# A change to a kernel

A Trainium2 kernel in Tile. Each change is traced through the code before it is run; then its result is given, and at the end why.

## The inputs

From the reference program:

~~~python
D_MODEL = 2048
BATCH = 1
SEQ = 512
DEPTH = 1
CHUNK = 64
D_MIX = D_MODEL
D_HGRN = D_MIX // 2
HGRN_HEAD_DIM = 128
HGRN_HEADS = D_HGRN // HGRN_HEAD_DIM
D_SSM = D_MIX - D_HGRN
SSM_HEAD_DIM = 64
SSM_HEADS = D_SSM // SSM_HEAD_DIM
SSM_GROUPS = 4
SSM_HPG = SSM_HEADS // SSM_GROUPS
SSM_STATE = 128
SSM_CONV = 4
SSM_CONV_DIM = D_SSM + 2 * SSM_GROUPS * SSM_STATE
D_IN_PROJ = 4 * D_HGRN + D_SSM + SSM_CONV_DIM + SSM_HEADS
D_FF = 5632
FFN_CONV = 3
N_MOD = 6
EPS = 1e-6
DT_MIN = 1e-3
DT_MAX = 1e-1
A_MIN = 1.0
A_MAX = 16.0
kernel_name = 'hybrid_hgrn2_ssd_convffn_adaln'
_first_inputs = setup_inputs
_narrow_inputs = setup_inputs
~~~

The reference program's inputs, by name, type and shape:

~~~text
x: float32 [1, 512, 2048]
c: float32 [1, 2048]
w_mod: float32 [1, 2048, 12288]
b_mod: float32 [1, 12288]
norm1_w: float32 [1, 2048]
w_in: float32 [1, 2048, 7184]
hgrn_lb: float32 [2, 1024]
hgrn_gnorm_w: float32 [1, 1024]
ssd_conv_w: float32 [1, 4, 2048]
ssd_conv_b: float32 [1, 2048]
ssd_dt_bias: float32 [1, 16]
ssd_a_log: float32 [1, 16]
ssd_d: float32 [1, 16]
ssd_norm_w: float32 [1, 1024]
w_out: float32 [1, 2048, 2048]
norm2_w: float32 [1, 2048]
ffn_w_up: float32 [1, 2048, 11264]
ffn_conv_w: float32 [1, 3, 11264]
ffn_conv_b: float32 [1, 11264]
ffn_w_down: float32 [1, 5632, 2048]
final_norm_w: float32 [2048]
~~~

## The kernel

This version passes the check below. Parts that the changes do not touch are left out, as marked.

~~~python
from contextlib import ExitStack
import concourse.bass as bass
from concourse import mybir
from concourse._compat import with_exitstack
from concourse.masks import make_identity
F32 = mybir.dt.float32
F32R = mybir.dt.float32r
I8 = mybir.dt.int8
AF = mybir.ActivationFunctionType
ALU = mybir.AluOpType
PSUM = bass.MemoryType.PSUM
P = 128
S = 512
NT = S // P
D = 2048
KT = D // P
DH = 1024
HEADS = 8
GROUPS = 4
HPG = 4
HD = 64
DFF = 5632
NF = DFF // P
EPS = 1e-6
C_Q, C_F, C_V, C_G, C_Z, C_X, C_B, C_C, C_DT = 0, 1024, 2048, 3072, 4096, 5120, 6144, 6656, 7168
SEGMENTS = ((0, 0, 2), (1, 0, 4), (0, 2, 6), (1, 4, 8), (0, 6, 12), (1, 8, 16), (0, 12, 16))
LEVELS = (1, 2, 4, 8, 16, 32, 64)
@with_exitstack
def hybrid_block_kernel(
# ... lines 30 to 34 left out
):
# ... lines 36 to 38 left out
    wmod, win, wout, wup, wdn = w_mod[0], w_in[0], w_out[0], ffn_w_up[0], ffn_w_down[0]
    cst = ctx.enter_context(tc.tile_pool(name="cst", bufs=1))
    big = ctx.enter_context(tc.tile_pool(name="big", bufs=15))
    wst = ctx.enter_context(tc.tile_pool(name="wst", bufs=3))
    modp = ctx.enter_context(tc.tile_pool(name="modp", bufs=3))
    tmp = ctx.enter_context(tc.tile_pool(name="tmp", bufs=10))
    sml = ctx.enter_context(tc.tile_pool(name="sml", bufs=3))
    psa = ctx.enter_context(tc.tile_pool(name="psa", bufs=6, space=PSUM))
    psm = ctx.enter_context(tc.tile_pool(name="psm", bufs=2, space=PSUM))
    uid = [0]
    def nm(s):
        uid[0] += 1
        return f"{s}_{uid[0]}"
    def E(dtype=F32, name="e"):
        return big.tile([P, 2048], dtype, tag="e", name=nm(name))
    def T(name="t", dtype=F32):
        return tmp.tile([P, 512], dtype, tag="t", name=nm(name))
    def ACC(name="acc"):
        return psa.tile([P, 512], F32, tag="acc", name=nm(name))
    def MIS(name="mis"):
        return psm.tile([P, 512], F32, tag="mis", name=nm(name))
    def SM(cols, name="s"):
        return sml.tile([P, cols], F32, tag=f"s{cols}", name=nm(name))
    def CT(shape, name, dtype=F32):
        return cst.tile(shape, dtype, tag=name, name=name)
    V, A, G, PE = nc.vector, nc.scalar, nc.gpsimd, nc.tensor
    def bc(ap, shape):
        return ap.unsqueeze(len(ap.shape)).broadcast_to(shape)
    ident = CT([P, P], "ident")
# ... lines 68 to 74 left out
    V.tensor_copy(out=tri64, in_=tri)
# ... lines 76 to 81 left out
    V.tensor_copy(out=l1m[0:64, 0:64], in_=suf[0:64, 0:64])
    V.tensor_scalar(out=l1m[64:128, 64:128], in0=tri[64:128, 64:128], scalar1=-1.0, scalar2=None, op0=ALU.mult)
# ... lines 84 to 86 left out
    one8 = tmp.tile([P, 256], I8, tag="t", name="one8")
    V.memset(one8, 1)
    for h in LEVELS:
        nb = P // (2 * h)
        m = CT([P, 256], f"lm{h}", I8)
        G.affine_select(out=m, in_=one8, pattern=[[0, 4], [-2 * h, nb], [0, h]], base=0,
                        channel_multiplier=1, compare_op=ALU.is_ge, fill=0.0)
        G.affine_select(out=m, in_=m, pattern=[[0, 4], [2 * h, nb], [0, h]], base=h - 1,
                        channel_multiplier=-1, compare_op=ALU.is_ge, fill=0.0)
        lmask[h] = m
    def vec_t(parts, name):
        rows = T(name + "r")
        n = sum(k for _, k in parts)
        r = 0
        for ap, k in parts:
            nc.scalar.dma_start(out=rows[r:r + k, 0:P], in_=ap)
            r += k
        ps = MIS()
        PE.transpose(out=ps[:, 0:n], in_=rows[0:n, 0:P], identity=ident[0:n, 0:n])
        t = CT([P, n], name)
        V.tensor_copy(out=t, in_=ps[:, 0:n])
        return t
    def r1(ap):
        return ap.rearrange("o (r p) -> (o r) p", p=P)
    def r2(ap):
        return ap.rearrange("o w (r p) -> (o w r) p", p=P)
    cT = vec_t([(r1(c), KT)], "cT")
    csig = SM(KT)
    A.activation(out=csig, in_=cT, func=AF.Sigmoid)
    V.tensor_tensor(out=cT, in0=cT, in1=csig, op=ALU.mult)
    p1 = vec_t([(r1(b_mod), 96), (r1(norm1_w), 16), (r1(norm2_w), 16)], "p1")
    bT, n1T, n2T = p1[:, 0:96], p1[:, 96:112], p1[:, 112:128]
    p2 = vec_t([(r1(hgrn_gnorm_w), 8), (r1(ssd_norm_w), 8), (r2(ssd_conv_w), 64), (r1(ssd_conv_b), 16),
                (hgrn_lb.rearrange("l (r p) -> (l r) p", p=P), 16)], "p2")
    gnT, snT, cwT, cbT = p2[:, 0:8], p2[:, 8:16], p2[:, 16:80], p2[:, 80:96]
    lb0, lb1 = p2[:, 96:104], p2[:, 104:112]
    lmx = SM(8)
    V.tensor_tensor(out=lmx, in0=lb0, in1=lb1, op=ALU.max)
    lbT, omlT = CT([P, 8], "lbT"), CT([P, 8], "omlT")
    le0, le1 = SM(8), SM(8)
    V.tensor_tensor(out=le0, in0=lb0, in1=lmx, op=ALU.subtract)
    V.tensor_tensor(out=le1, in0=lb1, in1=lmx, op=ALU.subtract)
    A.activation(out=le0, in_=le0, func=AF.Exp)
    A.activation(out=le1, in_=le1, func=AF.Exp)
    V.tensor_tensor(out=le1, in0=le1, in1=le0, op=ALU.add)
    V.reciprocal(out=le1, in_=le1)
    V.tensor_tensor(out=lbT, in0=le0, in1=le1, op=ALU.mult)
    V.tensor_scalar(out=omlT, in0=lbT, scalar1=-1.0, scalar2=1.0, op0=ALU.mult, op1=ALU.add)
    dtb = CT([16, 1], "dtb")
    nc.scalar.dma_start(out=dtb, in_=ssd_dt_bias.rearrange("o h -> h o"))
    an = CT([16, 1], "an")
    nc.scalar.dma_start(out=an, in_=ssd_a_log.rearrange("o h -> h o"))
    A.activation(out=an, in_=an, func=AF.Exp)
    V.tensor_scalar(out=an, in0=an, scalar1=-1.0, scalar2=None, op0=ALU.mult)
    dskip = CT([P, 16], "dskip")
    nc.scalar.dma_start(out=dskip, in_=ssd_d[0].partition_broadcast(P))
    def wchunk(dram, k0, nk, pieces):
        raw = wst.tile([P, 2, 512], F32, tag="raw", name=nm("raw"))
        hi = wst.tile([P, 2, 512], F32R, tag="hi", name=nm("whi"), bufs=2)
        lo = wst.tile([P, 2, 512], F32R, tag="lo", name=nm("wlo"), bufs=2)
        o = w = 0
        parts = []
        for c0, n in pieces:
            nc.sync.dma_start(
                out=raw[:, 0:nk, o:o + n],
                in_=dram[k0 * P:(k0 + nk) * P, c0:c0 + n].rearrange("(k p) n -> p k n", p=P))
            if n < P:
                shp = [P, nk, P // n, n]
                parts.append((hi[:, 0:nk, o:o + P].rearrange("p k (r n) -> p k r n", n=n),
                              lo[:, 0:nk, o:o + P].rearrange("p k (r n) -> p k r n", n=n),
                              raw[:, 0:nk, o:o + n].unsqueeze(2).broadcast_to(shp)))
            else:
                w = o + n
            o += n
        if w:
            parts.insert(0, (hi[:, 0:nk, 0:w], lo[:, 0:nk, 0:w], raw[:, 0:nk, 0:w]))
        with tc.high_priority(offset=600):
            for h_, l_, r_ in parts:
                A.copy(out=h_, in_=r_)
                V.tensor_tensor(out=l_, in0=r_, in1=h_.bitcast(F32), op=ALU.subtract)
        return hi, lo
    def mm3(ps, lh, ll, rh, rl, first, last):
        PE.matmul(out=ps, lhsT=lh, rhs=rh, start=first, stop=False)
        PE.matmul(out=ps, lhsT=lh, rhs=rl, start=False, stop=False)
        PE.matmul(out=ps, lhsT=ll, rhs=rh, start=False, stop=last)
    def mod_acc(u):
        acc = modp.tile([P, 512], F32, tag="macc", name=nm("macc"), bufs=2)[:, 0:256]
        for q in range(4):
            m = modp.tile([P, 4, 256], F32, tag="m", name=nm("m"))
            nc.sync.dma_start(out=m, in_=wmod[q * 512:(q + 1) * 512, u * 256:(u + 1) * 256].rearrange(
                "(k p) n -> p k n", p=P))
            for k in range(4):
                kt = 4 * q + k
                if kt == 0:
                    V.tensor_scalar(out=acc, in0=m[:, k, :], scalar1=cT[:, kt:kt + 1], scalar2=None, op0=ALU.mult)
                else:
                    V.scalar_tensor_tensor(out=acc, in0=m[:, k, :], scalar=cT[:, kt:kt + 1], in1=acc,
                                           op0=ALU.mult, op1=ALU.add)
        return acc
    modT = CT([P, 64], "modT")
    MCOL = {0: 0, 1: 16, 3: 32, 4: 48}
    def mod_col(part, j2):
        acc = mod_acc(part * 8 + j2)
        ps = MIS()
        for i in range(2):
            PE.matmul(out=ps[:, i:i + 1], lhsT=acc[:, i * P:(i + 1) * P], rhs=ones[:, 0:1], start=True, stop=True)
        k = 2 * j2
        o = MCOL[part] + k
        V.tensor_tensor(out=modT[:, o:o + 2], in0=ps[:, 0:2], in1=bT[:, part * 16 + k:part * 16 + k + 2], op=ALU.add)
        if part in (1, 4):
            nT = n1T if part == 1 else n2T
            V.scalar_tensor_tensor(out=modT[:, o:o + 2], in0=modT[:, o:o + 2], scalar=1.0, in1=nT[:, k:k + 2],
                                   op0=ALU.add, op1=ALU.mult)
    def mod_pair(j2):
        acc = modp.tile([P, 512], F32, tag="macc", name=nm("macc"), bufs=2)
        for q in range(8):
            m = modp.tile([P, 2, 512], F32, tag="m", name=nm("m"))
            for i, part in enumerate((1, 0)):
                c0 = part * D + j2 * 256
                nc.sync.dma_start(out=m[:, :, i * 256:(i + 1) * 256],
                                  in_=wmod[q * 256:(q + 1) * 256, c0:c0 + 256].rearrange("(k p) n -> p k n", p=P))
            for k in range(2):
                kt = 2 * q + k
                if kt == 0:
                    V.tensor_scalar(out=acc, in0=m[:, k, :], scalar1=cT[:, kt:kt + 1], scalar2=None, op0=ALU.mult)
                else:
                    V.scalar_tensor_tensor(out=acc, in0=m[:, k, :], scalar=cT[:, kt:kt + 1], in1=acc,
                                           op0=ALU.mult, op1=ALU.add)
        ps = MIS()
        for i in range(4):
            PE.matmul(out=ps[:, i:i + 1], lhsT=acc[:, i * P:(i + 1) * P], rhs=ones[:, 0:1], start=True, stop=True)
        k = 2 * j2
        V.tensor_tensor(out=modT[:, 16 + k:18 + k], in0=ps[:, 0:2], in1=bT[:, 16 + k:18 + k], op=ALU.add)
        V.scalar_tensor_tensor(out=modT[:, 16 + k:18 + k], in0=modT[:, 16 + k:18 + k], scalar=1.0,
                               in1=n1T[:, k:k + 2], op0=ALU.add, op1=ALU.mult)
        V.tensor_tensor(out=modT[:, k:k + 2], in0=ps[:, 2:4], in1=bT[:, k:k + 2], op=ALU.add)
    gates = {}
    def gate_tile(part):
        g = modp.tile([P, 2048], F32, tag="gate", name=nm("gate"), bufs=1)
        nc.scalar.dma_start(out=g, in_=b_mod[0, part * D:(part + 1) * D].partition_broadcast(P))
        gates[part] = g
    def mod_row(part, j2):
        acc = mod_acc(part * 8 + j2)
        ps = MIS()
        PE.matmul(out=ps[:, 0:256], lhsT=ones, rhs=acc, start=True, stop=True)
        g = gates[part][:, j2 * 256:(j2 + 1) * 256]
        V.tensor_tensor(out=g, in0=g, in1=ps[:, 0:256], op=ALU.add)
    def rstd_of(ssq, n, width):
        ms = SM(n, "ms")
        V.tensor_scalar(out=ms, in0=ssq, scalar1=1.0 / width, scalar2=EPS, op0=ALU.mult, op1=ALU.add)
        r = SM(n, "rstd")
        G.tensor_tensor(out=r, in0=ms, in1=expo[:, 0:n], op=ALU.pow)
        return r
    def rstd_bcast(rs):
        ps = MIS()
        for t in range(NT):
            PE.matmul(out=ps[:, t * P:(t + 1) * P], lhsT=rs[:, t:t + 1].broadcast_to([P, P]), rhs=ident,
                      start=True, stop=True)
        b = T("rstdb")
        A.copy(out=b, in_=ps)
        return b
    def transposed_one(src, dst, q, t, evac):
        ps = MIS()
        for j in range(4):
            PE.transpose(out=ps[:, j * P:(j + 1) * P], in_=src[:, (4 * q + j) * P:(4 * q + j + 1) * P], identity=ident)
        o = dst.rearrange("p (j s) -> p j s", j=4)[:, :, t * P:(t + 1) * P]
        i = ps.rearrange("p (j s) -> p j s", j=4)
        if evac % 2:
            A.copy(out=o, in_=i)
        else:
            V.tensor_copy(out=o, in_=i)
    def transposed(src_tiles, dst, q, evac):
        for t in range(NT):
            transposed_one(src_tiles[t], dst, q, t, t + evac)
    def modulate(src, kt, rb, a, sh, hi, lo):
        t = T("hm")
        V.scalar_tensor_tensor(out=t, in0=src, scalar=a, in1=rb, op0=ALU.mult, op1=ALU.mult)
        A.activation(out=hi, in_=t, func=AF.Identity, bias=sh)
        V.scalar_tensor_tensor(out=lo, in0=t, scalar=sh, in1=hi.bitcast(F32), op0=ALU.add, op1=ALU.subtract)
    xs_ = []
    for t in range(NT):
        xt = E(name="x")
        nc.sync.dma_start(out=xt, in_=xd[t * P:(t + 1) * P, :])
        xs_.append(xt)
    xT = [E(name="xT") for _ in range(4)]
    for t in range(NT):
        pq = SM(4, "pq")
        for j in range(4):
            junk = T("junk")
            A.activation(out=junk, in_=xs_[t][:, j * 512:(j + 1) * 512], func=AF.Square, accum_out=pq[:, j:j + 1])
        sq = SM(1, "sq")
        V.tensor_reduce(out=sq, in_=pq, op=ALU.add, axis=mybir.AxisListType.X)
        r = rstd_of(sq, 1, D)
        V.tensor_scalar(out=xs_[t], in0=xs_[t], scalar1=r, scalar2=None, op0=ALU.mult)
        for q in range(4):
            transposed_one(xs_[t], xT[q], q, t, q + t)
    hhi = [None] * KT
    hlo = [None] * KT
    htiles = {}
    def h_slot(kt):
        q, j = divmod(kt, 4)
        if j == 0:
            htiles[q] = (E(F32R, "hhi"), E(F32R, "hlo"))
        hi, lo = htiles[q]
        hhi[kt], hlo[kt] = hi[:, j * 512:(j + 1) * 512], lo[:, j * 512:(j + 1) * 512]
    def make_h1(kt):
        h_slot(kt)
        t = T("hm")
        src = xT[kt // 4][:, (kt % 4) * 512:(kt % 4 + 1) * 512]
        A.activation(out=t, in_=src, func=AF.Identity, scale=modT[:, 16 + kt:17 + kt], bias=modT[:, kt:kt + 1])
        A.copy(out=hhi[kt], in_=t)
        V.tensor_tensor(out=hlo[kt], in0=t, in1=hhi[kt].bitcast(F32), op=ALU.subtract)
    def make_h2(kt, src, rb):
        h_slot(kt)
        modulate(src, kt, rb, modT[:, 48 + kt:49 + kt], modT[:, 32 + kt:33 + kt], hhi[kt], hlo[kt])
    ytile = []
    def yv(t):
        return ytile[t // 2].rearrange("p (t f) -> p t f", t=2)[:, t % 2, :]
    xbc = {}
    def ssd_block(ps, g, which):
        ch = {0: 2 * g, 1: 2 * g + 1, 2: 8 + g, 3: 12 + g}[which]
        y = T("cy")
        A.activation(out=y, in_=ps, func=AF.Identity, scale=cwT[:, 48 + ch:49 + ch], bias=cbT[:, ch:ch + 1])
        for k in (1, 2, 3):
            V.scalar_tensor_tensor(out=y[:, k:], in0=ps[:, :S - k], scalar=cwT[:, (3 - k) * 16 + ch:(3 - k) * 16 + ch + 1],
                                   in1=y[:, k:], op0=ALU.mult, op1=ALU.add)
        sg = T("csg")
        A.activation(out=sg, in_=y, func=AF.Sigmoid)
        V.tensor_tensor(out=xbc[g][:, which, :], in0=y, in1=sg, op=ALU.mult)
# ... lines 316 to 318 left out
    e3 = CT([P, 3, 64], "e3")
    def ssd_dt(ps):
        n = 16
        xb, r, e, z, z2, p = (T(s) for s in ("xb", "re", "en", "zz", "z2", "pp"))
        xb, r, e, z, z2, p = (t[0:n, :] for t in (xb, r, e, z, z2, p))
        A.activation(out=xb, in_=ps[0:n, :], func=AF.Identity, bias=dtb)
        V.scalar_tensor_tensor(out=e, in0=xb, scalar=-1.0, in1=xb, op0=ALU.mult, op1=ALU.min)
        A.activation(out=e, in_=e, func=AF.Exp)
        V.tensor_scalar(out=z, in0=e, scalar1=2.0, scalar2=None, op0=ALU.add)
        V.reciprocal(out=z, in_=z)
        V.tensor_tensor(out=z, in0=z, in1=e, op=ALU.mult)
        V.tensor_tensor(out=z2, in0=z, in1=z, op=ALU.mult)
        V.tensor_scalar(out=p, in0=z2, scalar1=1.0 / 19, scalar2=None, op0=ALU.mult)
        for k in (17, 15, 13, 11, 9, 7, 5, 3):
            V.scalar_tensor_tensor(out=p, in0=p, scalar=1.0 / k, in1=z2, op0=ALU.add, op1=ALU.mult)
        V.scalar_tensor_tensor(out=p, in0=p, scalar=1.0, in1=z, op0=ALU.add, op1=ALU.mult)
        V.tensor_scalar(out=r, in0=xb, scalar1=0.0, scalar2=None, op0=ALU.max)
        V.scalar_tensor_tensor(out=r, in0=p, scalar=2.0, in1=r, op0=ALU.mult, op1=ALU.add)
        V.tensor_scalar(out=xb, in0=r, scalar1=an, scalar2=None, op0=ALU.mult)
        pt = MIS()
        for t in range(NT):
            PE.transpose(out=pt[:, t * 16:(t + 1) * 16], in_=r[:, t * P:(t + 1) * P], identity=ident[0:16, 0:16])
            PE.transpose(out=pt[:, 64 + t * 16:64 + (t + 1) * 16], in_=xb[:, t * P:(t + 1) * P], identity=ident[0:16, 0:16])
        V.tensor_copy(out=dtt, in_=pt[:, 0:64])
        V.tensor_copy(out=dta, in_=pt[:, 64:128])
        pc = MIS()
        for i, m in enumerate((tri, suf, ones, tri64, l1m)):
            PE.matmul(out=pc[:, i * 64:(i + 1) * 64], lhsT=m, rhs=dta, start=True, stop=True)
        A.activation(out=e3.rearrange("p a b -> p (a b)"), in_=pc[:, 0:192], func=AF.Exp)
        V.tensor_scalar(out=negb[:, :, :, 0].rearrange("p h c -> p c h"),
                        in0=pc[:, 192:256].rearrange("p (c h) -> p c h", h=16),
                        scalar1=-1.0, scalar2=None, op0=ALU.mult)
        V.tensor_copy(out=negb[:, :, :, 1].rearrange("p h c -> p c h"),
                      in_=pc[:, 256:320].rearrange("p (c h) -> p c h", h=16))
    def ssd_mix(g):
# ... lines 354 to 357 left out
        dt3 = dtt.rearrange("p (c h) -> p c h", h=16)
        hs = slice(4 * g, 4 * g + 4)
        if not ytile:
            ytile.extend([E(name="y"), E(name="y")])
        ea = E(name="xdt")
        xdt = ea[:, 0:1024].rearrange("p (c f) -> p c f", c=4)
        xdec = ea[:, 1024:2048].rearrange("p (c f) -> p c f", c=4)
        bt = T("bt").rearrange("p (c n) -> p c n", c=4)
        cbm = T("cbm").rearrange("p (c t) -> p c t", c=4)
        mt = E(name="mm").rearrange("p (h c t) -> p h c t", h=4, c=4)
        for cp in range(2):
            ps = MIS()
            for cc in range(2):
# ... lines 371 to 385 left out
        ps = MIS()
        for t in range(NT):
            PE.transpose(out=ps[:, t * P:(t + 1) * P], in_=xb[:, 2, t * P:(t + 1) * P], identity=ident)
        A.copy(out=bt, in_=ps.rearrange("p (c f) -> p c f", c=4))
        ps = MIS()
# ... lines 391 to 393 left out
        V.tensor_tensor(out=cbm, in0=ps.rearrange("p (c t) -> p c t", c=4),
                        in1=tri.unsqueeze(1).broadcast_to([P, 4, P]), op=ALU.mult)
        for h in range(4):
            hh = 4 * g + h
            ps = MIS()
            for cch in range(4):
                PE.matmul(out=ps[:, cch * P:(cch + 1) * P],
                          lhsT=dta[:, cch * 16 + hh:cch * 16 + hh + 1].broadcast_to([P, P]), rhs=tri64,
                          start=True, stop=True)
            m = mt[:, h, :, :].rearrange("p c (b t) -> p (c b) t", b=2)
            V.tensor_tensor(out=m, in0=ps.rearrange("p (a t) -> p a t", a=8),
                            in1=bc(negb[:, hh, :, :].rearrange("p c b -> p (c b)"), [P, 8, 64]), op=ALU.add)
            mf = mt[:, h, :, :].rearrange("p c t -> p (c t)")
            V.tensor_scalar(out=mf, in0=mf, scalar1=0.0, scalar2=None, op0=ALU.min)
            A.activation(out=mf, in_=mf, func=AF.Exp)
            V.tensor_tensor(out=mf, in0=mf, in1=cbm.rearrange("p c t -> p (c t)"), op=ALU.mult)
        hprev = None
        for cch in range(4):
            ps = MIS()
            for h in range(4):
                PE.matmul(out=ps[:, h * HD:(h + 1) * HD], lhsT=mt[:, h, cch, :],
                          rhs=xdt[:, cch, h * HD:(h + 1) * HD], start=True, stop=True)
            if cch > 0:
                PE.matmul(out=ps[:, 256:512], lhsT=xb[:, 3, cch * P:(cch + 1) * P], rhs=hprev, start=True, stop=True)
            yo = yv(cch)[:, g * 256:(g + 1) * 256]
            if cch > 0:
# ... lines 420 to 438 left out
    vtiles = {}
    orstd = CT([P, 8, 4], "orstd")
    def ov(t):
        return otile[t // 2].rearrange("p (t f) -> p t f", t=2)[:, t % 2, :]
    def hgrn_f(ps, h):
        f, k = T("F"), T("K")
        A.activation(out=f, in_=ps, func=AF.Sigmoid)
        V.tensor_scalar(out=f, in0=f, scalar1=omlT[:, h:h + 1], scalar2=lbT[:, h:h + 1], op0=ALU.mult, op1=ALU.add)
        A.activation(out=k, in_=ps, func=AF.Sigmoid, scale=-1.0)
        V.tensor_scalar(out=k, in0=k, scalar1=omlT[:, h:h + 1], scalar2=None, op0=ALU.mult)
        return f, k
    def hgrn_q(ps):
        q = T("q")
        A.activation(out=q, in_=ps, func=AF.Sigmoid)
        V.tensor_tensor(out=q, in0=q, in1=ps, op=ALU.mult)
        return q
    def hgrn_mix(h, f, k, q):
        vt = vtiles[h // 4].rearrange("p (c n) -> p c n", c=4)[:, :, (h % 4) * P:(h % 4 + 1) * P]
        att = T("att")
        ps = MIS()
        for cch in range(4):
            sl = slice(cch * P, (cch + 1) * P)
            PE.matmul(out=ps[:, sl], lhsT=k[:, sl], rhs=q[:, sl], start=True, stop=True)
        V.tensor_tensor(out=att.rearrange("p (c t) -> p c t", c=4), in0=ps.rearrange("p (c t) -> p c t", c=4),
                        in1=ident.unsqueeze(1).broadcast_to([P, 4, P]), op=ALU.mult)
        qd = T("Q")
        V.tensor_tensor(out=qd, in0=q, in1=f, op=ALU.mult)
        tt = T("T")
        tcur, toff = f, 0
        for lv in LEVELS:
            nb = S // (2 * lv)
            ps = MIS()
            npc = P // (2 * lv)
# ... lines 472 to 477 left out
            V.copy_predicated(out=av, mask=lmask[lv].rearrange("p (b j) -> p b j", j=lv),
                              data=ps[:, 0:256].rearrange("p (b j) -> p b j", j=lv))
            tv = tcur.rearrange("p (b two) -> p b two", two=2)
            V.tensor_tensor(out=qv[:, :, 1, :], in0=qv[:, :, 1, :], in1=bc(tv[:, :, 0], [P, nb, lv]), op=ALU.mult)
            V.tensor_tensor(out=kv[:, :, 0, :], in0=kv[:, :, 0, :], in1=bc(tv[:, :, 1], [P, nb, lv]), op=ALU.mult)
            tn = tt[:, toff:toff + nb]
            toff += nb
            V.tensor_tensor(out=tn, in0=tv[:, :, 0], in1=tv[:, :, 1], op=ALU.mult)
            tcur = tn
        kt_ = T("Kt")
        ps = MIS()
        for cch in range(4):
            PE.transpose(out=ps[:, cch * P:(cch + 1) * P], in_=k[:, cch * P:(cch + 1) * P], identity=ident)
        A.copy(out=kt_, in_=ps)
        po = MIS()
        st = None
        for cch in range(4):
# ... lines 495 to 509 left out
        for cch in range(4):
# ... lines 511 to 515 left out
        V.tensor_copy(out=orstd[:, h, :], in_=r)
    def feat_group(pieces, blocks, chunk_src=win, kts=range(0, KT, 2), accs=None, span=(0, KT)):
        accs = accs or [ACC() for _ in blocks]
        for k0 in kts:
            hi, lo = wchunk(chunk_src, k0, 2, pieces)
            for kk in range(2):
                kt = k0 + kk
                for a_, b_ in zip(accs, blocks):
                    lh, ll = hi[:, kk, b_], lo[:, kk, b_]
                    mm3(a_, lh, ll, hhi[kt], hlo[kt], kt == span[0], kt == span[1] - 1)
        return accs
    def tok_group(dram, c0, lhi, llo, order):
        accs = [ACC() for _ in range(NT)]
        n = len(order)
        for i in range(0, n, 2):
            hi, lo = wchunk(dram, order[i], 2, [(c0, 512)])
            for kk in range(2):
                kt = order[i] + kk
                for t in range(NT):
                    ts = slice(t * P, (t + 1) * P)
                    mm3(accs[t], lhi[kt][:, ts], llo[kt][:, ts], hi[:, kk, :], lo[:, kk, :],
                        i + kk == 0, i + kk == n - 1)
        return accs
    def bl(i):
        return slice(i * P, (i + 1) * P)
    sets = {
        0: [([(C_X, 256), (C_B, P), (C_C, P)], [(0, 0), (0, 1), (0, 2), (0, 3)]),
            ([(C_X + 256, 256)], [(1, 0), (1, 1)])],
        1: [([(C_X + 512, 256), (C_B + 2 * P, P), (C_C + 2 * P, P)], [(2, 0), (2, 1), (2, 2), (2, 3)]),
            ([(C_B + P, P), (C_C + P, P)], [(1, 2), (1, 3)])],
    }
    for g in range(3):
        xbc[g] = E(name="xbc").rearrange("p (b s) -> p b s", b=4)
    seen = set()
    have = 0
    for st, k0, k1 in SEGMENTS:
        accs = [[ACC() for _ in b] for _, b in sets[st]]
        for ka in range(k0, k1, 2):
            if ka == have:
                mod_pair(ka // 2)
                make_h1(ka)
                make_h1(ka + 1)
                have += 2
            for (pieces, blocks), ac in zip(sets[st], accs):
                feat_group(pieces, [bl(i) for i in range(len(blocks))], kts=[ka], accs=ac, span=(k0, k1))
        for (_, blocks), ac in zip(sets[st], accs):
            for (g, w), a_ in zip(blocks, ac):
                d_ = xbc[g][:, w, :]
                if st not in seen:
                    A.copy(out=d_, in_=a_)
                else:
                    V.tensor_tensor(out=d_, in0=d_, in1=a_, op=ALU.add)
                if k1 == KT:
                    ssd_block(d_, g, w)
        seen.add(st)
    gate_tile(2)
    todo = [(2, j) for j in range(8)] + [(4, j) for j in range(8)] + [(3, j) for j in range(8)]
    def background(n):
        for _ in range(n):
            if todo:
                part, j = todo.pop(0)
                (mod_row if part in (2, 5) else mod_col)(part, j)
    accs = feat_group([(C_DT, 16)], [bl(0)])
    ssd_dt(accs[0])
    accs = feat_group([(C_X + 768, 256), (C_B + 3 * P, P), (C_C + 3 * P, P)], [bl(i) for i in range(4)])
    ssd_mix(0)
    xbc[3] = E(name="xbc").rearrange("p (b s) -> p b s", b=4)
    for i in range(4):
        ssd_block(accs[i], 3, i)
    background(1)
    ssd_mix(1)
    pend = [lambda: ssd_mix(2), lambda: ssd_mix(3)]
    def flush(n=99):
        while pend and n:
            pend.pop(0)()
            n -= 1
    otile.extend([E(name="o"), E(name="o")])
    for grp in range(2):
        accs = tok_group(win, C_V + 512 * grp, hhi, hlo, list(range(KT)))
        vt = E(name="v")
        vtiles[grp] = vt
        for t in range(NT):
            A.copy(out=vt[:, t * 512:(t + 1) * 512], in_=accs[t])
        flush(1)
        background(2)
        for pr in range(2):
            h0 = 4 * grp + 2 * pr
            accs = feat_group([(C_F + P * h0, 256), (C_Q + P * h0, 256)], [bl(i) for i in range(4)])
            fk = [hgrn_f(accs[i], h0 + i) for i in range(2)]
            q = [hgrn_q(accs[2 + i]) for i in range(2)]
            for i in range(2):
                pend.append(lambda h=h0 + i, a=fk[i], b=q[i]: hgrn_mix(h, a[0], a[1], b))
            flush()
            background(2)
    for j in range(2):
        accs = tok_group(win, C_Z + 512 * j, hhi, hlo, list(range(KT)))
        ysq = SM(8, "ysq")
        for t in range(NT):
# ... lines 614 to 622 left out
        for t in range(NT):
            yo = yv(t)[:, j * 512:(j + 1) * 512]
            for i in range(2):
                V.tensor_scalar(out=yo[:, i * 256:(i + 1) * 256], in0=yo[:, i * 256:(i + 1) * 256],
                                scalar1=r[:, 2 * t + i:2 * t + i + 1], scalar2=None, op0=ALU.mult)
        background(2)
    for j in range(2):
        accs = tok_group(win, C_G + 512 * j, hhi, hlo, list(range(KT)))
        for t in range(NT):
            sg = T("gs")
# ... lines 633 to 642 left out
    def make_mix(kt):
        q, j = divmod(kt, 4)
        if q not in mt_:
            mt_[q] = (E(F32R, "mhi"), E(F32R, "mlo"))
        hi, lo = mt_[q][0][:, j * 512:(j + 1) * 512], mt_[q][1][:, j * 512:(j + 1) * 512]
        mhi[kt], mlo[kt] = hi, lo
        src, col, w = (ov, kt, gnT[:, kt:kt + 1]) if kt < 8 else (yv, kt - 8, snT[:, kt - 8:kt - 7])
        ps = MIS()
        for t in range(NT):
            PE.transpose(out=ps[:, t * P:(t + 1) * P], in_=src(t)[:, col * P:(col + 1) * P], identity=ident)
        A.activation(out=hi, in_=ps, func=AF.Copy, scale=w)
        V.scalar_tensor_tensor(out=lo, in0=ps, scalar=w, in1=hi.bitcast(F32), op0=ALU.mult, op1=ALU.subtract)
# ... lines 655 to 662 left out
    x1T = []
    ssq2 = CT([P, 4, 4], "ssq2")
    for q in range(4):
        accs = tok_group(wout, q * 512, mhi, mlo, order)
        cs = slice(q * 512, (q + 1) * 512)
        for t in range(NT):
            m = T("g1")
            V.tensor_tensor(out=m, in0=accs[t], in1=gates[2][:, cs], op=ALU.mult)
            V.tensor_tensor(out=x1[t][:, cs], in0=x1[t][:, cs], in1=m, op=ALU.add)
            A.activation(out=m, in_=x1[t][:, cs], func=AF.Square, accum_out=ssq2[:, t, q:q + 1])
        x1T.append(E(name="x1T"))
        transposed(x1, x1T[q], q, q)
        background(2)
    background(99)
    ssqs = SM(4, "ssq")
    V.tensor_reduce(out=ssqs, in_=ssq2, op=ALU.add, axis=mybir.AxisListType.X)
# ... lines 679 to 685 left out
        rows = T("fr")
        nc.scalar.dma_start(out=rows[0:2 * NF, 0:P], in_=fw[i * 2 * NF:(i + 1) * 2 * NF, :])
        ps = MIS()
        PE.transpose(out=ps[:, 0:2 * NF], in_=rows[0:2 * NF, 0:P], identity=ident[0:2 * NF, 0:2 * NF])
        V.tensor_copy(out=fcw[:, i * 2 * NF:(i + 1) * 2 * NF], in_=ps[:, 0:2 * NF])
    rows = T("fr")
    nc.scalar.dma_start(out=rows[0:2 * NF, 0:P], in_=r1(ffn_conv_b))
    ps = MIS()
    PE.transpose(out=ps[:, 0:2 * NF], in_=rows[0:2 * NF, 0:P], identity=ident[0:2 * NF, 0:2 * NF])
    V.tensor_copy(out=fcb, in_=ps[:, 0:2 * NF])
    gate_tile(5)
    todo.extend((5, j) for j in range(8))
    ahi, alo = [None] * NF, [None] * NF
    def conv3(ps, ch):
        y = T("fy")
        A.activation(out=y, in_=ps, func=AF.Identity, scale=fcw[:, 4 * NF + ch:4 * NF + ch + 1], bias=fcb[:, ch:ch + 1])
        V.scalar_tensor_tensor(out=y[:, 1:], in0=ps[:, :S - 1], scalar=fcw[:, 2 * NF + ch:2 * NF + ch + 1], in1=y[:, 1:],
                               op0=ALU.mult, op1=ALU.add)
        V.scalar_tensor_tensor(out=y[:, 2:], in0=ps[:, :S - 2], scalar=fcw[:, ch:ch + 1], in1=y[:, 2:],
                               op0=ALU.mult, op1=ALU.add)
        return y
    def up(u):
        f0 = 2 * u
        accs = feat_group([(f0 * P, 256), (DFF + f0 * P, 256)], [bl(0), bl(2), bl(1), bl(3)], chunk_src=wup)
        unit = E(F32R, "act")
        for i in range(2):
            f = f0 + i
            yg = conv3(accs[2 * i], f)
            yv_ = conv3(accs[2 * i + 1], NF + f)
            A.activation(out=yg, in_=yg, func=AF.Silu)
            V.tensor_tensor(out=yg, in0=yg, in1=yv_, op=ALU.mult)
            ahi[f], alo[f] = unit[:, i * 512:(i + 1) * 512], unit[:, 1024 + i * 512:1024 + (i + 1) * 512]
            A.copy(out=ahi[f], in_=yg)
            V.tensor_tensor(out=alo[f], in0=yg, in1=ahi[f].bitcast(F32), op=ALU.subtract)
    ssq3 = CT([P, 4, 4], "ssq3")
    def down(p, last):
        for q in range(4):
            accs = tok_group(wdn, q * 512, ahi, alo, list(range(4 * p, 4 * p + 4)))
            cs = slice(q * 512, (q + 1) * 512)
            for t in range(NT):
                m = T("g2")
                V.tensor_tensor(out=m, in0=accs[t], in1=gates[5][:, cs], op=ALU.mult)
                V.tensor_tensor(out=x1[t][:, cs], in0=x1[t][:, cs], in1=m, op=ALU.add)
                if last:
                    A.activation(out=m, in_=x1[t][:, cs], func=AF.Square, accum_out=ssq3[:, t, q:q + 1])
    NP = NF // 4
# ... lines 732 to 746 left out
    V.tensor_reduce(out=ssqs, in_=ssq3, op=ALU.add, axis=mybir.AxisListType.X)
# ... lines 748 to 754 left out
_INS = ['x', 'c', 'w_mod', 'b_mod', 'norm1_w', 'w_in', 'hgrn_lb', 'hgrn_gnorm_w', 'ssd_conv_w', 'ssd_conv_b',
        'ssd_dt_bias', 'ssd_a_log', 'ssd_d', 'ssd_norm_w', 'w_out', 'norm2_w', 'ffn_w_up', 'ffn_conv_w',
        'ffn_conv_b', 'ffn_w_down', 'final_norm_w']
_OUTS = [((1, 512, 2048), 'float32')]
def kernel(**inputs):
# ... lines 760 to 765 left out
    for name in _INS:
        a = _np.ascontiguousarray(inputs[name])
        arrays[f"in_{name}_dram"] = a
        args.append(nc.dram_tensor(f"in_{name}_dram", a.shape, mybir.dt.from_np(a.dtype), kind="ExternalInput").ap())
    for i, (shape, dtype) in enumerate(_OUTS):
        import numpy as np
        args.append(nc.dram_tensor(f"out_{i}_dram", shape, mybir.dt.from_np(np.dtype(dtype)), kind="ExternalOutput").ap())
# ... lines 773 to 777 left out
~~~

## The check

Each version is built for the chip and then run in the instruction-level simulator with its race detector on. The run must end, and the outputs must be finite and agree with the reference within bounds. A version can fail by a data race, a semaphore race, a deadlock, NaN or inf, wrong values, a read of memory that it has not written, or a refusal by the build. The simulator fills memory that was never written with NaN and refuses most reads of bytes that still belong to an earlier tile. Tile gives a tile its slot at its first write; tiles of one tag take their slots in the order in which the code first writes them, while other ready work may be reordered; a deadlock over slots is found when the kernel is built. The race detector takes semaphore waits and drains, with what follows from them, as order. Queue order serves between TensorE's matmuls and transposes, except in the row-tile case below; on another engine it does not order a compute instruction's write after an earlier compute instruction's read, whatever the distance. It also counts as data races, when nothing orders them, two engines on one PSUM bank and 32-partition quadrant, reads included; two matmuls from different row tiles of one tiling mode into one bank and quadrant; and two Pool instructions in which different Q7 cores both read or both write the same 16 partitions, the cores being counted from each operand's start partition. A wait on an engine's compute instruction covers its earlier compute instructions. Most reads of SBUF or PSUM bytes last written under another tensor's name are refused, padding included.

## Change 1, to the kernel above

~~~diff
--- before.py
+++ after.py
@@ -23,7 +23,8 @@
 NF = DFF // P
 EPS = 1e-6
 C_Q, C_F, C_V, C_G, C_Z, C_X, C_B, C_C, C_DT = 0, 1024, 2048, 3072, 4096, 5120, 6144, 6656, 7168
-SEGMENTS = ((0, 0, 2), (1, 0, 4), (0, 2, 6), (1, 4, 8), (0, 6, 12), (1, 8, 16), (0, 12, 16))
+SEGMENTS = ((0, 0, 2), (1, 0, 2), (2, 0, 4), (1, 2, 6), (0, 2, 8), (2, 4, 10), (1, 6, 12), (0, 8, 16), (2, 10, 16),
+            (1, 12, 16))
 LEVELS = (1, 2, 4, 8, 16, 32, 64)
 @with_exitstack
 def hybrid_block_kernel(
@@ -39,8 +40,8 @@
     wmod, win, wout, wup, wdn = w_mod[0], w_in[0], w_out[0], ffn_w_up[0], ffn_w_down[0]
     cst = ctx.enter_context(tc.tile_pool(name="cst", bufs=1))
     big = ctx.enter_context(tc.tile_pool(name="big", bufs=15))
-    wst = ctx.enter_context(tc.tile_pool(name="wst", bufs=3))
-    modp = ctx.enter_context(tc.tile_pool(name="modp", bufs=3))
+    wst = ctx.enter_context(tc.tile_pool(name="wst", bufs=6))
+    modp = ctx.enter_context(tc.tile_pool(name="modp", bufs=2))
     tmp = ctx.enter_context(tc.tile_pool(name="tmp", bufs=10))
     sml = ctx.enter_context(tc.tile_pool(name="sml", bufs=3))
     psa = ctx.enter_context(tc.tile_pool(name="psa", bufs=6, space=PSUM))
@@ -49,8 +50,8 @@
     def nm(s):
         uid[0] += 1
         return f"{s}_{uid[0]}"
-    def E(dtype=F32, name="e"):
-        return big.tile([P, 2048], dtype, tag="e", name=nm(name))
+    def E(dtype=F32, name="e", tag="e"):
+        return big.tile([P, 2048], dtype, tag=tag, name=nm(name), bufs={"e": 12, "y": 2, "a": 1}[tag])
     def T(name="t", dtype=F32):
         return tmp.tile([P, 512], dtype, tag="t", name=nm(name))
     def ACC(name="acc"):
@@ -94,12 +95,12 @@
         G.affine_select(out=m, in_=m, pattern=[[0, 4], [2 * h, nb], [0, h]], base=h - 1,
                         channel_multiplier=-1, compare_op=ALU.is_ge, fill=0.0)
         lmask[h] = m
-    def vec_t(parts, name):
+    def vec_t(parts, name, q=nc.gpsimd):
         rows = T(name + "r")
         n = sum(k for _, k in parts)
         r = 0
         for ap, k in parts:
-            nc.scalar.dma_start(out=rows[r:r + k, 0:P], in_=ap)
+            q.dma_start(out=rows[r:r + k, 0:P], in_=ap)
             r += k
         ps = MIS()
         PE.transpose(out=ps[:, 0:n], in_=rows[0:n, 0:P], identity=ident[0:n, 0:n])
@@ -110,36 +111,10 @@
         return ap.rearrange("o (r p) -> (o r) p", p=P)
     def r2(ap):
         return ap.rearrange("o w (r p) -> (o w r) p", p=P)
-    cT = vec_t([(r1(c), KT)], "cT")
+    cT = vec_t([(r1(c), KT)], "cT", nc.scalar)
     csig = SM(KT)
     A.activation(out=csig, in_=cT, func=AF.Sigmoid)
     V.tensor_tensor(out=cT, in0=cT, in1=csig, op=ALU.mult)
-    p1 = vec_t([(r1(b_mod), 96), (r1(norm1_w), 16), (r1(norm2_w), 16)], "p1")
-    bT, n1T, n2T = p1[:, 0:96], p1[:, 96:112], p1[:, 112:128]
-    p2 = vec_t([(r1(hgrn_gnorm_w), 8), (r1(ssd_norm_w), 8), (r2(ssd_conv_w), 64), (r1(ssd_conv_b), 16),
-                (hgrn_lb.rearrange("l (r p) -> (l r) p", p=P), 16)], "p2")
-    gnT, snT, cwT, cbT = p2[:, 0:8], p2[:, 8:16], p2[:, 16:80], p2[:, 80:96]
-    lb0, lb1 = p2[:, 96:104], p2[:, 104:112]
-    lmx = SM(8)
-    V.tensor_tensor(out=lmx, in0=lb0, in1=lb1, op=ALU.max)
-    lbT, omlT = CT([P, 8], "lbT"), CT([P, 8], "omlT")
-    le0, le1 = SM(8), SM(8)
-    V.tensor_tensor(out=le0, in0=lb0, in1=lmx, op=ALU.subtract)
-    V.tensor_tensor(out=le1, in0=lb1, in1=lmx, op=ALU.subtract)
-    A.activation(out=le0, in_=le0, func=AF.Exp)
-    A.activation(out=le1, in_=le1, func=AF.Exp)
-    V.tensor_tensor(out=le1, in0=le1, in1=le0, op=ALU.add)
-    V.reciprocal(out=le1, in_=le1)
-    V.tensor_tensor(out=lbT, in0=le0, in1=le1, op=ALU.mult)
-    V.tensor_scalar(out=omlT, in0=lbT, scalar1=-1.0, scalar2=1.0, op0=ALU.mult, op1=ALU.add)
-    dtb = CT([16, 1], "dtb")
-    nc.scalar.dma_start(out=dtb, in_=ssd_dt_bias.rearrange("o h -> h o"))
-    an = CT([16, 1], "an")
-    nc.scalar.dma_start(out=an, in_=ssd_a_log.rearrange("o h -> h o"))
-    A.activation(out=an, in_=an, func=AF.Exp)
-    V.tensor_scalar(out=an, in0=an, scalar1=-1.0, scalar2=None, op0=ALU.mult)
-    dskip = CT([P, 16], "dskip")
-    nc.scalar.dma_start(out=dskip, in_=ssd_d[0].partition_broadcast(P))
     def wchunk(dram, k0, nk, pieces):
         raw = wst.tile([P, 2, 512], F32, tag="raw", name=nm("raw"))
         hi = wst.tile([P, 2, 512], F32R, tag="hi", name=nm("whi"), bufs=2)
@@ -170,9 +145,9 @@
         PE.matmul(out=ps, lhsT=lh, rhs=rl, start=False, stop=False)
         PE.matmul(out=ps, lhsT=ll, rhs=rh, start=False, stop=last)
     def mod_acc(u):
-        acc = modp.tile([P, 512], F32, tag="macc", name=nm("macc"), bufs=2)[:, 0:256]
+        acc = modp.tile([P, 512], F32, tag="macc", name=nm("macc"))[:, 0:256]
         for q in range(4):
-            m = modp.tile([P, 4, 256], F32, tag="m", name=nm("m"))
+            m = wst.tile([P, 4, 256], F32, tag="raw", name=nm("m"))
             nc.sync.dma_start(out=m, in_=wmod[q * 512:(q + 1) * 512, u * 256:(u + 1) * 256].rearrange(
                 "(k p) n -> p k n", p=P))
             for k in range(4):
@@ -198,9 +173,9 @@
             V.scalar_tensor_tensor(out=modT[:, o:o + 2], in0=modT[:, o:o + 2], scalar=1.0, in1=nT[:, k:k + 2],
                                    op0=ALU.add, op1=ALU.mult)
     def mod_pair(j2):
-        acc = modp.tile([P, 512], F32, tag="macc", name=nm("macc"), bufs=2)
+        acc = modp.tile([P, 512], F32, tag="macc", name=nm("macc"))
         for q in range(8):
-            m = modp.tile([P, 2, 512], F32, tag="m", name=nm("m"))
+            m = wst.tile([P, 2, 512], F32, tag="raw", name=nm("m"))
             for i, part in enumerate((1, 0)):
                 c0 = part * D + j2 * 256
                 nc.sync.dma_start(out=m[:, :, i * 256:(i + 1) * 256],
@@ -212,6 +187,7 @@
                 else:
                     V.scalar_tensor_tensor(out=acc, in0=m[:, k, :], scalar=cT[:, kt:kt + 1], in1=acc,
                                            op0=ALU.mult, op1=ALU.add)
+            yield
         ps = MIS()
         for i in range(4):
             PE.matmul(out=ps[:, i:i + 1], lhsT=acc[:, i * P:(i + 1) * P], rhs=ones[:, 0:1], start=True, stop=True)
@@ -220,6 +196,8 @@
         V.scalar_tensor_tensor(out=modT[:, 16 + k:18 + k], in0=modT[:, 16 + k:18 + k], scalar=1.0,
                                in1=n1T[:, k:k + 2], op0=ALU.add, op1=ALU.mult)
         V.tensor_tensor(out=modT[:, k:k + 2], in0=ps[:, 2:4], in1=bT[:, k:k + 2], op=ALU.add)
+        make_h1(k)
+        make_h1(k + 1)
     gates = {}
     def gate_tile(part):
         g = modp.tile([P, 2048], F32, tag="gate", name=nm("gate"), bufs=1)
@@ -268,7 +246,7 @@
         xt = E(name="x")
         nc.sync.dma_start(out=xt, in_=xd[t * P:(t + 1) * P, :])
         xs_.append(xt)
-    xT = [E(name="xT") for _ in range(4)]
+    xT = [E(name="xT", tag="a" if q == 3 else "e") for q in range(4)]
     for t in range(NT):
         pq = SM(4, "pq")
         for j in range(4):
@@ -280,6 +258,32 @@
         V.tensor_scalar(out=xs_[t], in0=xs_[t], scalar1=r, scalar2=None, op0=ALU.mult)
         for q in range(4):
             transposed_one(xs_[t], xT[q], q, t, q + t)
+    p1 = vec_t([(r1(b_mod), 96), (r1(norm1_w), 16), (r1(norm2_w), 16)], "p1")
+    bT, n1T, n2T = p1[:, 0:96], p1[:, 96:112], p1[:, 112:128]
+    p2 = vec_t([(r1(hgrn_gnorm_w), 8), (r1(ssd_norm_w), 8), (r2(ssd_conv_w), 64), (r1(ssd_conv_b), 16),
+                (hgrn_lb.rearrange("l (r p) -> (l r) p", p=P), 16)], "p2")
+    gnT, snT, cwT, cbT = p2[:, 0:8], p2[:, 8:16], p2[:, 16:80], p2[:, 80:96]
+    lb0, lb1 = p2[:, 96:104], p2[:, 104:112]
+    lmx = SM(8)
+    V.tensor_tensor(out=lmx, in0=lb0, in1=lb1, op=ALU.max)
+    lbT, omlT = CT([P, 8], "lbT"), CT([P, 8], "omlT")
+    le0, le1 = SM(8), SM(8)
+    V.tensor_tensor(out=le0, in0=lb0, in1=lmx, op=ALU.subtract)
+    V.tensor_tensor(out=le1, in0=lb1, in1=lmx, op=ALU.subtract)
+    A.activation(out=le0, in_=le0, func=AF.Exp)
+    A.activation(out=le1, in_=le1, func=AF.Exp)
+    V.tensor_tensor(out=le1, in0=le1, in1=le0, op=ALU.add)
+    V.reciprocal(out=le1, in_=le1)
+    V.tensor_tensor(out=lbT, in0=le0, in1=le1, op=ALU.mult)
+    V.tensor_scalar(out=omlT, in0=lbT, scalar1=-1.0, scalar2=1.0, op0=ALU.mult, op1=ALU.add)
+    dtb = CT([16, 1], "dtb")
+    nc.gpsimd.dma_start(out=dtb, in_=ssd_dt_bias.rearrange("o h -> h o"))
+    an = CT([16, 1], "an")
+    nc.gpsimd.dma_start(out=an, in_=ssd_a_log.rearrange("o h -> h o"))
+    A.activation(out=an, in_=an, func=AF.Exp)
+    V.tensor_scalar(out=an, in0=an, scalar1=-1.0, scalar2=None, op0=ALU.mult)
+    dskip = CT([P, 16], "dskip")
+    nc.gpsimd.dma_start(out=dskip, in_=ssd_d[0].partition_broadcast(P))
     hhi = [None] * KT
     hlo = [None] * KT
     htiles = {}
@@ -358,13 +362,13 @@
         dt3 = dtt.rearrange("p (c h) -> p c h", h=16)
         hs = slice(4 * g, 4 * g + 4)
         if not ytile:
-            ytile.extend([E(name="y"), E(name="y")])
-        ea = E(name="xdt")
+            ytile.extend([E(name="y", tag="y"), E(name="y", tag="y")])
+        ea = E(name="xdt", tag="a")
         xdt = ea[:, 0:1024].rearrange("p (c f) -> p c f", c=4)
         xdec = ea[:, 1024:2048].rearrange("p (c f) -> p c f", c=4)
         bt = T("bt").rearrange("p (c n) -> p c n", c=4)
         cbm = T("cbm").rearrange("p (c t) -> p c t", c=4)
-        mt = E(name="mm").rearrange("p (h c t) -> p h c t", h=4, c=4)
+        mt = [T("mm").rearrange("p (c t) -> p c t", c=4) for _ in range(4)]
         for cp in range(2):
             ps = MIS()
             for cc in range(2):
@@ -400,10 +404,10 @@
                 PE.matmul(out=ps[:, cch * P:(cch + 1) * P],
                           lhsT=dta[:, cch * 16 + hh:cch * 16 + hh + 1].broadcast_to([P, P]), rhs=tri64,
                           start=True, stop=True)
-            m = mt[:, h, :, :].rearrange("p c (b t) -> p (c b) t", b=2)
+            m = mt[h].rearrange("p c (b t) -> p (c b) t", b=2)
             V.tensor_tensor(out=m, in0=ps.rearrange("p (a t) -> p a t", a=8),
                             in1=bc(negb[:, hh, :, :].rearrange("p c b -> p (c b)"), [P, 8, 64]), op=ALU.add)
-            mf = mt[:, h, :, :].rearrange("p c t -> p (c t)")
+            mf = mt[h].rearrange("p c t -> p (c t)")
             V.tensor_scalar(out=mf, in0=mf, scalar1=0.0, scalar2=None, op0=ALU.min)
             A.activation(out=mf, in_=mf, func=AF.Exp)
             V.tensor_tensor(out=mf, in0=mf, in1=cbm.rearrange("p c t -> p (c t)"), op=ALU.mult)
@@ -411,7 +415,7 @@
         for cch in range(4):
             ps = MIS()
             for h in range(4):
-                PE.matmul(out=ps[:, h * HD:(h + 1) * HD], lhsT=mt[:, h, cch, :],
+                PE.matmul(out=ps[:, h * HD:(h + 1) * HD], lhsT=mt[h][:, cch, :],
                           rhs=xdt[:, cch, h * HD:(h + 1) * HD], start=True, stop=True)
             if cch > 0:
                 PE.matmul(out=ps[:, 256:512], lhsT=xb[:, 3, cch * P:(cch + 1) * P], rhs=hprev, start=True, stop=True)
@@ -440,13 +444,11 @@
     orstd = CT([P, 8, 4], "orstd")
     def ov(t):
         return otile[t // 2].rearrange("p (t f) -> p t f", t=2)[:, t % 2, :]
-    def hgrn_f(ps, h):
-        f, k = T("F"), T("K")
+    def hgrn_f(ps, h, f, k):
         A.activation(out=f, in_=ps, func=AF.Sigmoid)
         V.tensor_scalar(out=f, in0=f, scalar1=omlT[:, h:h + 1], scalar2=lbT[:, h:h + 1], op0=ALU.mult, op1=ALU.add)
         A.activation(out=k, in_=ps, func=AF.Sigmoid, scale=-1.0)
         V.tensor_scalar(out=k, in0=k, scalar1=omlT[:, h:h + 1], scalar2=None, op0=ALU.mult)
-        return f, k
     def hgrn_q(ps):
         q = T("q")
         A.activation(out=q, in_=ps, func=AF.Sigmoid)
@@ -461,10 +463,9 @@
             PE.matmul(out=ps[:, sl], lhsT=k[:, sl], rhs=q[:, sl], start=True, stop=True)
         V.tensor_tensor(out=att.rearrange("p (c t) -> p c t", c=4), in0=ps.rearrange("p (c t) -> p c t", c=4),
                         in1=ident.unsqueeze(1).broadcast_to([P, 4, P]), op=ALU.mult)
-        qd = T("Q")
+        qd = q
         V.tensor_tensor(out=qd, in0=q, in1=f, op=ALU.mult)
-        tt = T("T")
-        tcur, toff = f, 0
+        tcur = f
         for lv in LEVELS:
             nb = S // (2 * lv)
             ps = MIS()
@@ -480,10 +481,8 @@
             tv = tcur.rearrange("p (b two) -> p b two", two=2)
             V.tensor_tensor(out=qv[:, :, 1, :], in0=qv[:, :, 1, :], in1=bc(tv[:, :, 0], [P, nb, lv]), op=ALU.mult)
             V.tensor_tensor(out=kv[:, :, 0, :], in0=kv[:, :, 0, :], in1=bc(tv[:, :, 1], [P, nb, lv]), op=ALU.mult)
-            tn = tt[:, toff:toff + nb]
-            toff += nb
-            V.tensor_tensor(out=tn, in0=tv[:, :, 0], in1=tv[:, :, 1], op=ALU.mult)
-            tcur = tn
+            V.tensor_tensor(out=tv[:, :, 0], in0=tv[:, :, 0], in1=tv[:, :, 1], op=ALU.mult)
+            tcur = tv[:, :, 0]
         kt_ = T("Kt")
         ps = MIS()
         for cch in range(4):
@@ -543,48 +542,47 @@
             ([(C_X + 256, 256)], [(1, 0), (1, 1)])],
         1: [([(C_X + 512, 256), (C_B + 2 * P, P), (C_C + 2 * P, P)], [(2, 0), (2, 1), (2, 2), (2, 3)]),
             ([(C_B + P, P), (C_C + P, P)], [(1, 2), (1, 3)])],
+        2: [([(C_X + 768, 256), (C_B + 3 * P, P), (C_C + 3 * P, P)], [(3, 0), (3, 1), (3, 2), (3, 3)]),
+            ([(C_DT, 16)], [None])],
     }
-    for g in range(3):
+    for g in range(4):
         xbc[g] = E(name="xbc").rearrange("p (b s) -> p b s", b=4)
+    dtraw = T("dtraw")[0:16, :]
+    steps = [(p, q) for p in range(8) for q in range(9)]
+    gens = [mod_pair(p) for p in range(8)]
+    def advance(p, q=8):
+        while steps and steps[0] <= (p, q):
+            next(gens[steps.pop(0)[0]], None)
     seen = set()
-    have = 0
+    n_piece = 0
     for st, k0, k1 in SEGMENTS:
         accs = [[ACC() for _ in b] for _, b in sets[st]]
         for ka in range(k0, k1, 2):
-            if ka == have:
-                mod_pair(ka // 2)
-                make_h1(ka)
-                make_h1(ka + 1)
-                have += 2
+            advance(ka // 2)
             for (pieces, blocks), ac in zip(sets[st], accs):
                 feat_group(pieces, [bl(i) for i in range(len(blocks))], kts=[ka], accs=ac, span=(k0, k1))
+            n_piece += 1
+            tgt = n_piece * 3
+            advance(*divmod(9 + tgt, 9))
         for (_, blocks), ac in zip(sets[st], accs):
-            for (g, w), a_ in zip(blocks, ac):
-                d_ = xbc[g][:, w, :]
+            for b_, a_ in zip(blocks, ac):
+                src, d_ = (a_[0:16, :], dtraw) if b_ is None else (a_, xbc[b_[0]][:, b_[1], :])
                 if st not in seen:
-                    A.copy(out=d_, in_=a_)
+                    A.copy(out=d_, in_=src)
                 else:
-                    V.tensor_tensor(out=d_, in0=d_, in1=a_, op=ALU.add)
-                if k1 == KT:
-                    ssd_block(d_, g, w)
+                    V.tensor_tensor(out=d_, in0=d_, in1=src, op=ALU.add)
+                if k1 == KT and b_ is not None:
+                    ssd_block(d_, *b_)
+        if k1 == KT and st == 2:
+            ssd_dt(dtraw)
         seen.add(st)
-    gate_tile(2)
     todo = [(2, j) for j in range(8)] + [(4, j) for j in range(8)] + [(3, j) for j in range(8)]
     def background(n):
         for _ in range(n):
             if todo:
                 part, j = todo.pop(0)
                 (mod_row if part in (2, 5) else mod_col)(part, j)
-    accs = feat_group([(C_DT, 16)], [bl(0)])
-    ssd_dt(accs[0])
-    accs = feat_group([(C_X + 768, 256), (C_B + 3 * P, P), (C_C + 3 * P, P)], [bl(i) for i in range(4)])
-    ssd_mix(0)
-    xbc[3] = E(name="xbc").rearrange("p (b s) -> p b s", b=4)
-    for i in range(4):
-        ssd_block(accs[i], 3, i)
-    background(1)
-    ssd_mix(1)
-    pend = [lambda: ssd_mix(2), lambda: ssd_mix(3)]
+    pend = [lambda g=g: ssd_mix(g) for g in (0, 2, 3, 1)]
     def flush(n=99):
         while pend and n:
             pend.pop(0)()
@@ -596,17 +594,25 @@
         vtiles[grp] = vt
         for t in range(NT):
             A.copy(out=vt[:, t * 512:(t + 1) * 512], in_=accs[t])
-        flush(1)
-        background(2)
+        if grp == 0:
+            flush(2)
+        else:
+            background(1)
         for pr in range(2):
             h0 = 4 * grp + 2 * pr
             accs = feat_group([(C_F + P * h0, 256), (C_Q + P * h0, 256)], [bl(i) for i in range(4)])
-            fk = [hgrn_f(accs[i], h0 + i) for i in range(2)]
+            fkt = E(name="FK", tag="a").rearrange("p (a s) -> p a s", a=4)
+            fk = [(fkt[:, 2 * i, :], fkt[:, 2 * i + 1, :]) for i in range(2)]
+            for i in range(2):
+                hgrn_f(accs[i], h0 + i, *fk[i])
             q = [hgrn_q(accs[2 + i]) for i in range(2)]
             for i in range(2):
                 pend.append(lambda h=h0 + i, a=fk[i], b=q[i]: hgrn_mix(h, a[0], a[1], b))
             flush()
-            background(2)
+            if grp + pr > 0:
+                if not gates:
+                    gate_tile(2)
+                background(2)
     for j in range(2):
         accs = tok_group(win, C_Z + 512 * j, hhi, hlo, list(range(KT)))
         ysq = SM(8, "ysq")
@@ -625,7 +631,7 @@
             for i in range(2):
                 V.tensor_scalar(out=yo[:, i * 256:(i + 1) * 256], in0=yo[:, i * 256:(i + 1) * 256],
                                 scalar1=r[:, 2 * t + i:2 * t + i + 1], scalar2=None, op0=ALU.mult)
-        background(2)
+        background(1)
     for j in range(2):
         accs = tok_group(win, C_G + 512 * j, hhi, hlo, list(range(KT)))
         for t in range(NT):
@@ -670,7 +676,7 @@
             V.tensor_tensor(out=m, in0=accs[t], in1=gates[2][:, cs], op=ALU.mult)
             V.tensor_tensor(out=x1[t][:, cs], in0=x1[t][:, cs], in1=m, op=ALU.add)
             A.activation(out=m, in_=x1[t][:, cs], func=AF.Square, accum_out=ssq2[:, t, q:q + 1])
-        x1T.append(E(name="x1T"))
+        x1T.append(E(name="x1T", tag=("y", "y", "a", "e")[q]))
         transposed(x1, x1T[q], q, q)
         background(2)
     background(99)
@@ -707,7 +713,7 @@
     def up(u):
         f0 = 2 * u
         accs = feat_group([(f0 * P, 256), (DFF + f0 * P, 256)], [bl(0), bl(2), bl(1), bl(3)], chunk_src=wup)
-        unit = E(F32R, "act")
+        unit = E(F32R, "act", tag=("y", "y", "a")[u % 3])
         for i in range(2):
             f = f0 + i
             yg = conv3(accs[2 * i], f)
~~~

### Trace

1. Hunks in order.
- `SEGMENTS`: ten segments, now with a set 2.
- `wst` bufs 3 to 6, `modp` 3 to 2.
- `E` gains `tag`, with `bufs={"e": 12, "y": 2, "a": 1}`.
- `vec_t` takes a DMA queue; the p1/p2/dtb/an/dskip code moves below the x transposes and onto gpsimd.
- `mod_acc` and `mod_pair` take `m` from tag `raw`; `mod_pair` becomes a generator that ends in `make_h1`.
- `xT[3]` goes to tag `a`.
- `ssd_mix`: `ytile` to `y`, `ea` (xdt) to `a`, `mt` becomes four tiles of tag `t`.
- `hgrn_f` writes into given f and k; `hgrn_mix` works in place on q and f.
- Set 2, four xbc tiles, `dtraw`, and a stepper `advance`.
- `pend` starts as ssd_mix of 0, 2, 3, 1; `flush(2)` only in grp 0; `FK` is an `a` tile.
- `gate_tile(2)` is later; background counts change; x1T and act use `y` and `a`.

2. Space. big: 12 + 2 + 1 = 15 slots of 8 KiB, as before. wst `raw` grows from 3 to 6 slots of 4 KiB, +12 KiB. modp loses three `m` slots of 4 KiB, -12 KiB; `macc` stays at two slots and `gate` at one. The sum is unchanged.

3. Segment coverage. Set 0: 0-2, 2-8, 8-16. Set 1: 0-2, 2-6, 6-12, 12-16. Set 2: 0-4, 4-10, 10-16. Each covers 0..16 once. `span=(k0, k1)` gives start at k0 and stop at k1-1. Accumulators per segment: 6, 6 and 5, against 6 `psa` banks. `ACC` tiles are a bank each, so one group's `start` flag clears no other group's bits; the Trainium skill's PSUM page says a first matmul clears written-bits over its whole bank and quadrants.

4. Stepper. `steps` holds 72 pairs; each generator yields 8 times and its ninth `next` runs the tail, with default None. Trip 1: `advance(0)` finishes pair 0, so h tiles 0 and 1 exist before `feat_group` with ka=0. Then n_piece=1, tgt=3, `divmod(12, 9)` = (1, 3). Middle: n_piece=12, divmod(45, 9) = (5, 0), so pair 4 is complete. Last: n_piece=24, divmod(81, 9) = (9, 0), and nothing is left to pop. In every trip `advance(ka // 2)` completes the pair before use. `bT` and `n1T` are assigned before any generator starts. Closed.

5. Tag `e`, 12 slots, in the loop. Written: x 4, xT[0..2] 3, h q=0 2, xbc0 and xbc1 after segment 0, xbc2 after segment 1: twelve. xbc3 is the 13th and takes an x slot, free once the transposes are done. h q=1 begins at pair 2, step index 26, reached with n_piece=6; xT[0] is done after pair 1, so the live set is xT1, xT2, 4 h, 4 xbc = 10. At q=2: xT2, 6, 4 = 11. At q=3: 8 + 4 = 12, with xT[3] in `a`. This fits exactly.

6. New reads. `dtraw` is `T("dtraw")[0:16, :]`; its first segment copies into it from `a_[0:16, :]`, later ones add, and `ssd_dt(dtraw)` reads rows 0:16. Written before read. The six `T` tiles of `ssd_dt` plus `dtraw` are 7 of 10.

7. `vtiles[0]`. After the loop, 8 h and 4 xbc fill tag `e`. `vt = E(name="v")` is first written by `A.copy` before `flush(2)`. Does it hang? It waits for an xbc slot. xbc[0] is last read in `ssd_mix(0)`, which by its printed lines takes `y`, `a`, `t` and MIS tiles, no `e` tile. The accumulators that vt's copies hold are `psa` banks, which `ssd_mix` does not use in the printed lines. Other ready work may run first, so ssd_mix(0) can finish and vt receives its slot.

8. Tag `a`, one slot, by first-write order. xT[3] is first, released after `make_h1(15)`. Then `flush(2)` pops ssd_mix(0) and ssd_mix(2): xdt(0), xdt(2), each released when its own mix ends. `pend` is then [ssd_mix(3), ssd_mix(1)].

9. grp 0, pr 0. `fkt = E(name="FK", tag="a")...` is first written in `hgrn_f(accs[i], h0 + i, *fk[i])` through `A.activation(out=f, ...)`. Only after that come the appends of hgrn_mix(0) and hgrn_mix(1), and then `flush()`. The list is popped from the front: ssd_mix(3), ssd_mix(1), hgrn_mix(0), hgrn_mix(1). So the order of `a` is xdt(2), FK(0), xdt(3), xdt(1).

10. When is FK(0) released? Its f and k are read in `hgrn_mix`: `lhsT=k[:, sl]` and `in0=q, in1=f`, for heads 0 and 1. Both run after ssd_mix(3) and ssd_mix(1) in code. xdt(3) cannot get the only slot until they have run. Could the scheduler run hgrn_mix(0) and (1) ahead of ssd_mix(3) and (1)?

11. Test on tag `t`, 10 slots. hgrn_q writes two q tiles. ssd_mix(3) then writes at least bt, cbm and four mm: 8 held. The mm tiles are read by `lhsT=mt[h][:, cch, :], rhs=xdt[:, cch, ...]`, which needs xdt(3). ssd_mix(1) adds bt and cbm: 10. Its mm tiles find no slot, as mm(3) cannot be released. `att = T("att")` of hgrn_mix(0) is written later in the same tag, so it must queue behind mm(1). It gets no slot.

12. Test on tag `e` as well. With ssd_mix 3 and 1 undone, the live tiles are 8 h, xbc[3], xbc[1] and vt0 = 11. `ov(t)` spans otile[0] and otile[1], two more tiles for hgrn_mix's four token blocks, 13 against 12. If the left-out output writes go there, as `ov` indicates, the second one needs an xbc that only ssd_mix(3) or (1) frees. This is a second cycle.

13. The cycle: xdt(3) waits for FK(0); FK(0) waits for hgrn_mix(0) and (1); att in hgrn_mix(0) waits for mm(1); mm(1) waits for mm(3); mm(3) waits for the matmul on xdt(3). The lines that write xdt are left out (ssd_mix is partly left out), but the matmul that reads it is printed, and its first write belongs to ssd_mix(3). No later reader of FK exists and `a` has one slot. No reordering of other work breaks it.

14. Remaining places. In `hgrn_mix`, `tv[:, :, 0]` is written elementwise in place after the qv product has read it; Tile orders that, and q is read by the first matmuls before `qd` overwrites it. The rest of hgrn_mix is partly left out. grp 1 has no ssd_mix left in `pend`, so FK there is followed only by its own heads. x1T and act tags rotate after earlier users have ended.

15. Forecast: the segment loop, space and new reads hold. The fault met first is the one-slot tag `a`: FK for heads 0 and 1 is written ahead of xdt(3) and xdt(1) yet is consumed after them. It does not depend on timing, and the build should report it as a deadlock over slots.

Verdict before the run: it deadlocks (chance of passing: 5 in 100).

### Result

The version deadlocked.

~~~text
DeadlockException: Deadlock detected!
Tile gate_1407_8428 (needed by I-8429, InstDMACopy from kernel.py::204) is waiting for a slot of tag 'gate' of pool 'modp' (bufs=1); all of that tag's slots are held by gate_724_4001.
Tile xdt_537_3028 (needed by I-3040, InstTensorTensor from kernel.py::382) is waiting for a slot of tag 'a' of pool 'big' (bufs=1); all of that tag's slots are held by FK_534_3013.
Tile mis_546_3051 (needed by I-3052, InstMatmult from kernel.py::392) is waiting for a slot of tag 'mis' of pool 'psm' (bufs=2); all of that tag's slots are held by mis_544_3035, mis_545_3043.
Tile whi_748_4124 (needed by I-4127, InstTensorCopy from kernel.py::140) is waiting for a slot of tag 'hi' of pool 'wst' (bufs=2); all of that tag's slots are held by whi_742_4064, whi_745_4094.
Tile acc_739_4061 (needed by I-4075, InstMatmult from kernel.py::144) is waiting for a slot of tag 'acc' of pool 'psa' (bufs=6); all of that tag's slots are held by acc_643_3502, acc_644_3503, acc_645_3504, acc_646_3505, acc_737_4059, acc_738_4060.
Tile m_767_4309 (needed by I-4310, InstDMACopy from kernel.py::151) is waiting for a slot of tag 'raw' of pool 'wst' (bufs=6); all of that tag's slots are held by raw_747_4123, raw_750_4153, raw_753_4183, raw_756_4213, raw_759_4243, raw_762_4273.
If the tiles on a line above must be live at the same time, raise bufs= for their tag or give some of them another tag.
  line 779, in kernel: with _tile.TileContext(nc) as tc:
~~~

## Why change 1 failed

Another version passed the same check. Against the failing version:

~~~diff
--- before.py
+++ after.py
@@ -595,7 +595,7 @@
         for t in range(NT):
             A.copy(out=vt[:, t * 512:(t + 1) * 512], in_=accs[t])
         if grp == 0:
-            flush(2)
+            flush()
         else:
             background(1)
         for pr in range(2):
~~~

Tag `a` of pool `big` has one slot, and tiles of a tag take it in the code order of their first writes. In grp 0, `flush(2)` runs only ssd_mix(0) and ssd_mix(2). Then pr 0 writes FK through `hgrn_f(accs[i], h0 + i, *fk[i])`, and only afterwards does `flush()` pop ssd_mix(3), ssd_mix(1), hgrn_mix(0), hgrn_mix(1). So FK stands ahead of xdt(3), while FK's last readers, the two hgrn_mix calls, stand behind ssd_mix(3) and ssd_mix(1).

The message names that pair: `xdt_537_3028` waits for tag `a`, held by `FK_534_3013`. Beside it, `mis_546_3051` waits with both `mis` slots held. Both `mis` slots are held by tiles made just after xdt's; likely they await work that needs xdt(3). hgrn_mix needs a `mis` tile, which comes later in that tag's order, so FK is never released. The `hi`, `acc`, `raw` and `gate` lines are likely work queued behind this.

The repair, `flush()` in grp 0, runs all four ssd_mix calls before FK's first write. It cures the order. The rule, slots granted at first write in code order, is stated with the check; the message gives the holder. In the kernel before the change xdt was an `e` tile and F and K were `t` tiles, so no single slot tied them.

On a chip. The build stops while the instructions are being ordered, so no program exists and nothing reaches a chip.

The trace in hindsight. Steps 8 to 10 decided it: one slot, with FK written before xdt(3) and read after it. Step 11 closed the cycle through tag `t`; the message shows it at `mis`, with bufs=2, and lists no `t` tile. hgrn_mix's first `ps = MIS()` comes after the `mis` tiles of both ssd_mix calls, so that route also closes.

Step 12's second cycle is not in the message, where tag `e` does not appear; it leaned on left-out lines. It is a consequence of ssd_mix 3 and 1 not running, and the passing version runs them first. Steps 11 and 13 also rested on left-out parts of ssd_mix. The pass settles steps 3 to 7 and 14 under this check. The `t` holdings in steps 11 and 13 do not arise: bt(3) is first written from `mis_546`, which gets no slot, so ssd_mix(3) stops before it takes any `t` tile, and att only queues behind those tiles in the tag's order. In step 5, pair 2 is completed in the sixth trip by `advance(ka // 2)`, while `n_piece` is still 5; its slot counts stand.

To carry over. When tiles of different routines are moved onto a one-slot tag, list their first writes in code order, deferred lambdas included, and check that each holder's last reader needs nothing that stands behind the next first write.
